# A change to a kernel

A Trainium2 kernel in raw Bass for eight cores. Each change is traced through the code before it is run; then its result is given, and at the end why.

## The inputs

From the reference program:

~~~python
D_MODEL = 1024
BATCH = 32
SEQ = 2048
DEPTH = 1
N_META = 16
D_CONV = D_MODEL
CONV_WIDTH = 3
GLA_HEADS = 4
DK = D_MODEL // 2
DV = D_MODEL
HEAD_K = DK // GLA_HEADS
HEAD_V = DV // GLA_HEADS
GATE_RANK = 16
GATE_NORMALIZER = 16.0
CHUNK = 64
EPS = 1e-6
IN_SPLITS = (D_CONV, D_CONV, D_CONV, D_CONV, DK, DK, DV, DV, GATE_RANK, GATE_RANK, D_MODEL, D_MODEL)
N_IN = sum(IN_SPLITS)
kernel_name = "hybrid_gated_shortconv_bigla_block"
def setup_inputs(seed: int = 0) -> dict:
    key = jax.random.key(seed)
    ks = jax.random.split(key, 16)
    nrm = lambda k, shape, scale: jax.random.normal(k, shape, jnp.float32) * scale
    return {
        "x": nrm(ks[0], (BATCH, SEQ, D_MODEL), 1.0),
        "meta_tokens": nrm(ks[1], (N_META, D_MODEL), 1.0),
        "norm_pre": 1.0 + nrm(ks[2], (DEPTH, D_MODEL), 0.05),
        "w_in": nrm(ks[3], (DEPTH, D_MODEL, N_IN), D_MODEL ** -0.5),
        "conv_w": nrm(ks[4], (DEPTH, CONV_WIDTH, D_CONV), CONV_WIDTH ** -0.5),
        "w_gate_fwd": nrm(ks[5], (DEPTH, GATE_RANK, DK), GATE_RANK ** -0.5),
        "b_gate_fwd": nrm(ks[6], (DEPTH, DK), 0.1),
        "w_gate_bwd": nrm(ks[7], (DEPTH, GATE_RANK, DK), GATE_RANK ** -0.5),
        "b_gate_bwd": nrm(ks[8], (DEPTH, DK), 0.1),
        "gla_norm": 1.0 + nrm(ks[9], (DEPTH, HEAD_V), 0.05),
        "w_out_conv": nrm(ks[10], (DEPTH, D_CONV, D_MODEL), D_CONV ** -0.5),
        "w_out_gla": nrm(ks[11], (DEPTH, DV, D_MODEL), DV ** -0.5),
        "w_merge_out": nrm(ks[12], (DEPTH, D_MODEL, D_MODEL), D_MODEL ** -0.5),
        "norm_post": 1.0 + nrm(ks[13], (DEPTH, D_MODEL), 0.05),
    }
~~~

## The kernel

This version passes the check below. Parts that the changes do not touch are left out, as marked.

~~~python
import numpy as np
import ml_dtypes
from contextlib import ExitStack
import concourse.bass as bass
import concourse.mybir as mybir
from concourse.bass_utils import run_bass_kernel_spmd
F32 = mybir.dt.float32
BF16 = mybir.dt.bfloat16
U16 = mybir.dt.uint16
AF = mybir.ActivationFunctionType
ALU = mybir.AluOpType
N_CORES = 8
D = 1024
SEQ = 2048
# ... lines 15 to 42 left out
W_TOTAL = _o
class Op:
    __slots__ = ("eng", "fn", "deps", "sig", "need", "semkey", "idx", "end")
    def __init__(self, eng, fn, semkey=None):
        self.eng = eng
# ... lines 48 to 51 left out
        self.semkey = semkey
# ... lines 53 to 56 left out
DMA_LAT = 2.0
XBAR_LAT = 3.5
DMA_RATE = 240e3
class Sched:
# ... lines 61 to 66 left out
        self.free = {e: 0.0 for e in self.ENGS}
# ... lines 68 to 71 left out
    def add(self, eng, fn, reads=(), writes=(), semkey=None, extra=(), cost=0.1, table=None, nbytes=0, lat=DMA_LAT):
        op = Op(eng, fn, semkey)
# ... lines 74 to 89 left out
        if eng == "pe":
            deps = {d: None for d in deps if not (d.eng == "pe" and d.semkey is None)}
# ... lines 92 to 94 left out
        for d in op.deps:
            e = d.end + (LAT if (d.eng != eng or d.semkey is not None) else 0.0)
# ... lines 97 to 101 left out
        if self.starts is not None:
            slack = ready
            if eng == "pe":
                for d in op.deps:
                    if d.semkey is None and d.end + MARGIN > slack:
                        slack = d.end + MARGIN
            self.starts.append((eng, slack, t))
        if semkey is not None:
# ... lines 110 to 157 left out
        self.free, self.table = self.saved
    def finalize(self):
        for e in self.ENGS:
            for op in self.ops[e]:
                best = {}
                keep = []
                for d in op.deps:
                    if d.semkey is not None:
# ... lines 166 to 171 left out
        for e in self.ENGS:
            c = 0
            for op in self.ops[e]:
                if op.semkey is None and op.need:
# ... lines 176 to 179 left out
        for e in self.ENGS:
            for op in self.ops[e]:
                if op.semkey is not None:
                    cnt[op.semkey] = cnt.get(op.semkey, 0) + 1
                    op.sig = (("dma", op.semkey), 16 * cnt[op.semkey])
                    dma_ops.append(op)
        for op in dma_ops:
            if op.semkey in self.shared_all:
                op.sig = (("dma", op.semkey), 16 * cnt[op.semkey])
        self.dma_keys = list(cnt.keys())
    def emit(self, eng, e, sems):
        waited = {}
        for op in self.ops[eng]:
# ... lines 193 to 197 left out
            for s, v in need.items():
                if waited.get(s, 0) >= v:
# ... lines 200 to 205 left out
            if op.semkey is not None:
# ... lines 207 to 216 left out
        self.after = after
class ListScheduler:
    def __init__(self, S, state):
        self.S = S
        self.state = state
        self.chains = {}
        self.order = []
# ... lines 224 to 236 left out
        S = self.S
# ... lines 238 to 240 left out
        before = dict(S.free)
# ... lines 242 to 261 left out
    def run(self):
        pos = {c: 0 for c in self.order}
        left = sum(len(c) for c in self.chains.values())
        while left:
            best = None
            for c in self.order:
# ... lines 268 to 280 left out
            assert best is not None, [(c, self.chains[c][pos[c]].name, [a for a in self.chains[c][pos[c]].after if a not in self.done])
                                      for c in self.order if pos[c] < len(self.chains[c])]
            _, c, it = best
            it.fn()
            if it.name is not None:
                self.done.add(it.name)
            pos[c] += 1
            left -= 1
TOL = 0.02
PRESS, PWEIGHT = 4.0, 1.0
BACKLOG = 3.0
GRAN = 256
# ... lines 293 to 299 stand in the diff
    meta_d = din("meta", [16, D])
    w_d = din("w_all", [W_TOTAL // 256, 256])
    gpre_d = din("gpre_bc", [128, D])
    gpost_d = din("gpost_bc", [128, D])
# ... lines 304 to 310 left out
    y_d = nc.dram_tensor("y", [NB, SEQ, D], F32, kind="ExternalOutput").ap()
    wsc_d = nc.dram_tensor("wsc", [W_TOTAL // 256, 256], BF16, kind="Internal").ap()
    wst_d = nc.dram_tensor("wst", [24 * 128 * 8, 256], BF16, kind="Internal").ap()
    smeta_d = nc.dram_tensor("smeta", [4, 128, 256], F32, kind="Internal").ap()
    es = ExitStack()
    def sb(name, shape, dt):
        return es.enter_context(nc.sbuf_tensor("sb_" + name, list(shape), dt))
# ... lines 318 to 324 stand in the diff
    class Buf:
        def __init__(self, region, off, size):
            self.region = region
            self.off = off
            self.size = size
        def __call__(self, dt=BF16, a=0, n=None, p=None):
            es_ = 4 if dt == F32 else 2
            if n is None:
                n = self.size // es_ - a
            o = self.off + a * es_
            p0, p1 = p if p is not None else (0, 128)
            ap = REG[self.region][p0:p1, o // 2:(o + n * es_) // 2]
            if dt != BF16:
                ap = ap.bitcast(dt)
            return ap, [(self.region, g) for g in range(o // GRAN, (o + n * es_ - 1) // GRAN + 1)]
# ... lines 340 to 353 left out
    pmeta = sb("pmeta", [128, 8], BF16)
    phalo = sb("phalo", [128, 8], BF16)
    psp = [es.enter_context(nc.psum_tensor(f"ps{i}", [128, 1024], F32)) for i in range(4)]
    psb = [psp[i // 2][:, (i % 2) * 512:(i % 2) * 512 + 512] for i in range(8)]
# ... lines 358 to 365 stand in the diff
        def free_n(ap):
            n = 1
            for d in ap.shape[1:]:
# ... lines 369 to 372 left out
        def nps(hold=False):
            best = None
            for i in range(8):
# ... lines 376 to 378 left out
                t = max([S.last_w[k].end if k in S.last_w else 0.0] + [r.end for r in S.readers.get(k, ())])
# ... lines 380 to 387 left out
        def npk():
            best = None
            for i in range(8):
# ... lines 391 to 393 left out
                t = max([S.free["pe"]] + [S.last_w[k].end if k in S.last_w else 0.0] + [r.end for r in S.readers.get(k, ())])
# ... lines 395 to 443 left out
        def ecost(eng, n, fast):
            if eng == "pool":
                return 0.15 + 2.17e-3 * n
            return 0.15 + (0.52e-3 if fast else 1.04e-3) * n
        def tt(eng, out, a, b, op, r, w):
            S.add(eng, lambda e: e.tensor_tensor(out=out, in0=a, in1=b, op=op), r, w,
                  cost=ecost(eng, free_n(out), narrow(out, a, b)))
# ... lines 451 to 456 left out
        def cp(eng, out, in_, r, w, scale=None):
# ... lines 458 to 471 left out
        def dma(q, out, in_, r, w, semkey, nbytes):
            return S.add(q, lambda e: e.dma_start(out=out, in_=in_), r, w, semkey=semkey, nbytes=nbytes)
        def dtr(out, in_, r, w, semkey, nbytes):
            return S.add("sp", lambda e: e.dma_start_transpose(out, in_), r, w, semkey=semkey, nbytes=nbytes, lat=XBAR_LAT)
# ... lines 476 to 481 left out
        def wsrc(t, blk):
            off, cols, _ = BLK_OFF[blk]
            return t[off // 256:(off + 128 * cols) // 256, :].rearrange("(p a) n -> p (a n)", p=128)
        def wcols(blk):
            return 1024 if blk[0] == "S" else 512 if blk[0] == "Y" else BLK_OFF[blk][1]
        def ssrc(pair, z):
            return wst_d[pair * 1024:(pair + 1) * 1024, :].rearrange("(p a) n -> p (a n)", p=128)[:, z * 1024:(z + 1) * 1024]
        class WPool:
            def __init__(self, name, bufs):
                self.name = name
                self.bufs = bufs
                self.seq = []
                G["wf", name] = tuple(range(len(bufs)))
            def reserve(self, blk, after=()):
                n = len(self.seq)
                first = blk[0] not in "SY" and blk not in first_use
                first_use.add(blk)
                self.seq.append((blk, first))
                put("W" + self.name, lambda: self.load(n), None,
                    [("SA", 0, {"W1": 1, "V": 2, "W2": 3}[self.name])] if n == 0 else after)
                return (self, n)
            def ap(self, n):
                cols = wcols(self.seq[n][0])
                return self.bufs[G["ws", self.name, n]](BF16, 0, cols)
            def load(self, n):
                if not G["wf", self.name]:
                    raise NotReady()
                blk, first = self.seq[n]
                s = G["wf", self.name][0]
                G["wf", self.name] = G["wf", self.name][1:]
                G["ws", self.name, n] = s
                ap, k = self.ap(n)
                if blk[0] == "S":
                    _, pair, z = blk
                    dma("sp", ap, ssrc(pair, z), [("wst", pair, z)], k, ("w", self.name, s), 1 << 18)
                elif blk[0] == "Y":
                    dma("sp", ap, wsrc(wsc_d, blk[1])[:, 512:1024], [("wsc", blk[1])], k, ("w", self.name, s), 1 << 17)
                elif first:
                    dma("pool", ap, wsrc(w_d, blk), [], k, ("wc", self.name, s), 512 * BLK_OFF[blk][1])
                else:
                    dma("sp", ap, wsrc(wsc_d, blk), [("wsc", blk)], k, ("w", self.name, s), 256 * BLK_OFF[blk][1])
            def buf(self, n):
                if ("ws", self.name, n) not in G:
                    raise NotReady()
                return self.bufs[G["ws", self.name, n]]
            def rel(self, n):
                blk, first = self.seq[n]
                ap, k = self.ap(n)
                s = G.pop(("ws", self.name, n))
                if first:
# ... lines 532 to 538 stand in the diff
        def rel(h):
            h[0].rel(h[1])
        uT = [Buf("uT", k * 4096, 4096) for k in range(8)]
        onT = [Buf("onT", h * 8192, 8192) for h in range(4)]
        kraw, qraw = Buf("AT", 0, 2 * KB), Buf("AT", 2 * KB, 2 * KB)
        e1 = Buf("AT", 4 * KB, 8 * KB)
        ccb = [Buf("CS", i * 2048, 2048) for i in range(2)]
        pvb = [Buf("CS", 4096 + i * 2304, 2304) for i in range(2)]
        tcb = [Buf("CS", 8704 + i * 2048, 2048) for i in range(2)]
        szb = [Buf("CS", 12800 + i * 1024, 1024) for i in range(2)]
        p7junk = Buf("TB", 0, 2048)
        ta = [Buf("CS", z * 2048, 2048) for z in range(2)]
        tb2 = [Buf("CS", 4096 + z * 2048, 2048) for z in range(2)]
        sdA = [Buf("CS", 8192 + z * 2048, 2048) for z in range(3)]
        def sdL(dt):
# ... lines 554 to 560 stand in the diff
        SBs = [Buf("OS", 3072 + i * 512, 512) for i in range(5)]
        KTf = Buf("KT", 0, 2 * KB)
        KTb = [Buf("OS", 5632, 512), Buf("OS", 6144, 512), Buf("CS", 15872, 512)]
        SM = [Buf("CS", 14848 + i * 512, 512) for i in range(2)]
# ... lines 565 to 572 stand in the diff
        usA = [Buf("TF", 0, 2048), Buf("KT", 0, 2048)]
        metax = Buf("CS", 0, 4096)
        metau = Buf("CS", 4096, 2048)
        def proj(h, coff, M, t0, n, bank, bk, po=0):
            wb = wbuf(h)
            for k in range(8):
                w_ap, wkk = wb(BF16, k * 128 + coff, M)
                u_ap, uk = uT[k](BF16, t0, n)
                mm(bank[po:po + M, 0:n], w_ap, u_ap, k == 0, k == 7, wkk + uk, bk)
        def sq_stat(xv, xk, u_ap, u_k, np_=128):
            ms, msk = nstat()
            act(u_ap, xv, AF.Square, xk, msk + u_k, scale=1.0 / 32.0, accum=ms[0:np_, 0:1])
            return ms, msk
        def rsqrt(out, in_, eps, n, r, w, np_=128):
            ts("pool", out, in_, eps, 1.0, ALU.add, ALU.mult, r, w)
            S.add("pool", lambda e: e.tensor_tensor(out=out, in0=out, in1=cst[0:np_, 0:n], op=ALU.pow), w + ["cst"], w, cost=0.6)
# ... lines 589 to 605 left out
        def load_x0(i):
            xv, xk = xst[i](F32)
# ... lines 608 to 619 left out
        for (dst, src, key) in [(smask[:], smask_d, "smask"), (convw[:], convw_d, "convw"), (maskb[:], maskb_d, "maskb"),
                                (glag[:], glag_d, "glag")]:
# ... lines 622 to 680 left out
        def meta_ktr():
# ... lines 682 to 684 left out
            t_ap, t_k = ktm(BF16, 0, 128, p=(0, 16))
# ... lines 686 to 694 left out
        def meta_state(hd):
# ... lines 696 to 698 left out
            t_ap, t_k = ktm(BF16, 0, 128, p=(0, 16))
# ... lines 700 to 735 left out
        def gates(H):
            pairs = [npair(), npair()]
# ... lines 738 to 756 left out
        def expo(H, d, q):
            e_ap, e_k = e1(F32, d * 1024, 1024)
            o_ap, o_k = H.qin(d) if q else H.kin(d)
# ... lines 760 to 763 left out
        def gmul(H, d, q):
            o_ap, o_k = H.qin(d) if q else H.kin(d)
# ... lines 766 to 794 left out
        def f_tr(H):
            s_ap, s_k = H.kin(0)
            o_ap, o_k = KTf(BF16)
# ... lines 798 to 832 left out
        def b_T(H, u):
            n0 = 6 - 2 * (u % 4)
            s_ap, s_k = H.kin(1, n0 * 128, 256)
            o_ap, o_k = KTb[u % 3](BF16)
# ... lines 837 to 861 left out
        def b_O(H, u):
# ... lines 863 to 879 left out
            for z in range(2):
                o_ap, o_k = ON[(H.hd * 8 + u) % 3](BF16, (1 - z) * 256, 256)
# ... lines 882 to 886 left out
        def b_M(H, u):
            bank, bk, ms, msk = G.pop(("bo", u))
            for z in range(2):
                o_ap, o_k = ON[(H.hd * 8 + u) % 3](BF16, (1 - z) * 256, 256)
                ts("dve", o_ap, bank[:, z * 256:(z + 1) * 256], ms[:, 2 + z:3 + z], None, ALU.mult, ALU.bypass, bk + msk, o_k)
            drop(bk)
        def b_X(H, u):
            n0 = 6 - 2 * (u % 4)
            s_ap, s_k = ON[(H.hd * 8 + u) % 3](BF16)
            o_ap, o_k = onT[H.hd](BF16, (H.half * 8 + n0) * 256, 512)
            dtr(o_ap.rearrange("p (c k) -> p c k", c=4), s_ap, s_k, o_k, ("ox", (H.hd * 8 + u) % 3), 1 << 17)
        def onv(j, t, n):
            ap, keys = onT[j // 2](BF16, t * 256, n * 256)
            keys = [k for i in range(n) for k in onT[j // 2](BF16, (t + i) * 256 + (j % 2) * 128, 128)[1]]
# ... lines 901 to 906 left out
        def r_mul(j, s):
            bank, bk = G.pop(("rb", j, s))
            o_ap, o_k = onv(j, 4 * s, 4)
            stt(o_ap, bank[:, 0:512].rearrange("p (i k) -> p i k", i=4), glag[:, j % 2:j % 2 + 1], o_ap, ALU.mult, ALU.mult,
                bk + o_k + ["glag"], o_k)
# ... lines 912 to 915 left out
        def tsums(b, hh, gates_):
            t0 = hh * 1024
            b11, b12, b21, b22 = uTv(0, t0), uTv(0, t0 + 512), uTv(4, t0), uTv(4, t0 + 512)
            o = []
            for bf in TT:
                ap, k = bf(BF16)
                o.append((ap.rearrange("p (k t) -> p k t", k=4), k))
# ... lines 923 to 933 stand in the diff
            tt("dve", S2[0], S1[0], x1, ALU.subtract, S1[1] + xk1, S2[1])
            tt("dve", S4[0], x2, S2[0], ALU.subtract, xk2 + S2[1], S4[1])
            tt("dve", S3[0], x1, y1, ALU.subtract, xk1 + yk1, S3[1])
# ... lines 937 to 942 stand in the diff
                self.h = [w2.reserve(X), w2.reserve(("S", pair, 0)), w2.reserve(("S", pair, 1)), w2.reserve(("Y", Y))]
                self.bk = {}
            def mul(self, bk, hi, wo, rhs, first):
                bank, bkk = bk
                wb = wbuf(self.h[hi])
# ... lines 948 to 953 left out
            def tt(self, i):
                return lambda k: TT[i](BF16, k * 512, 512)
            def keep(self, bk, z):
                o_ap, o_k = self.sd[z](F32)
                act(o_ap, bk[0][:, 0:512], AF.Copy, bk[1], o_k)
# ... lines 959 to 962 left out
            def p1(self):
                a = self.bank("a", True)
                self.mul(a, 0, 0, self.u(0, 0), True)
                self.keep(a, 0)
            def p5(self):
# ... lines 968 to 980 stand in the diff
                rel(self.h[0])
                self.done(0, 0, a)
            def p3(self):
# ... lines 984 to 987 left out
            def p7(self):
                b_ = self.bank("b")
                self.mul(b_, 2, 512, self.tt(2), False)
                rel(self.h[2])
                self.total(1, b_, self.sd[2])
            def p4(self):
                b_ = self.bank("b")
                self.mul(b_, 3, 0, self.tt(3), False)
                rel(self.h[3])
                self.done(1, 0, b_)
            def units(self, me, names):
                return {p: (fn, names.get(p, ("sv",) + me + (p,)), [("TT", me[0], me[1], ti)] if ti is not None else [])
                        for p, fn, ti in (("p1", self.p1, None), ("p5", self.p5, 0), ("p6", self.p6, 1), ("p2", self.p2, None),
                                          ("p3", self.p3, None), ("p7", self.p7, 2), ("p4", self.p4, 3))}
        def ycT(hh, j):
            if hh == 1 and j < 2:
                return Buf("ycX", j * 2048, 2048)
            return Buf("ycT", j * 2048, 2048)
        def conv_units(b, hh, j, r=None):
            t0 = hh * 1024
# ... lines 1008 to 1014 stand in the diff
                for k in range(8):
                    w_ap, wkk = wb(BF16, k * 128, 128)
                    u_ap, uk = uT[k](BF16, 1024, 1)
# ... lines 1018 to 1024 left out
            def cc(s):
                bank, bk = nps()
                proj(hs["cc"], 0, 128, t0 + s * 512, 512, bank, bk)
                o_ap, o_k = ccb[s](F32)
                act(o_ap, bank[:, 0:512], AF.Copy, bk, o_k)
                if s == 1:
                    if hh == 0:
                        bank, bk = halo(hs["cc"])
                        sx, sxk = nstat()
# ... lines 1034 to 1041 stand in the diff
                c_ap, c_k = ccb[s](F32)
                o_ap, o_k = pv(BF16, 1 + s * 512, 512)
                tt("dve", o_ap, bank[:, 0:512], c_ap, ALU.mult, bk + c_k, o_k)
                if s == 1:
                    if hh == 0:
                        bank, bk = halo(hs["cx"])
                        sx, sxk = G.pop(("sx", me))
                        r_ap, r_k = pv(BF16, 1025, 1)
# ... lines 1050 to 1058 stand in the diff
                if hh == 0:
                    cp("pool", l_ap, pmeta[:, j:j + 1], [("pm", j)], l_k)
                    e_ap, e_k = pv(BF16, 1024, 1)
                    cp("pool", phalo[:, j:j + 1], e_ap, e_k, [("ph", j)])
                else:
                    cp("pool", l_ap, phalo[:, j:j + 1], [("ph", j)], l_k)
                    r_ap, r_k = pv(BF16, 1025, 1)
                    mset("pool", r_ap, 0.0, r_k)
            def tap(s, x):
                t_ap, t_k = tcb[s](F32)
                a_ap, a_k = pv(BF16, x + s * 512, 512)
                if x == 1:
                    act(t_ap, a_ap, AF.Copy, a_k + ["convw"], t_k, scale=convw[:, j, 1:2])
                else:
                    stt(t_ap, a_ap, convw[:, j, x:x + 1], t_ap, ALU.mult, ALU.add, a_k + ["convw"] + t_k, t_k)
            def z(s):
                bank, bk = nps()
# ... lines 1076 to 1082 stand in the diff
                z_ap, z_k = szb[s](BF16)
                tt("pool", t_ap, t_ap, z_ap, ALU.mult, t_k + z_k, t_k)
            def cb(s):
                bank, bk = nps()
                proj(hs["cb"], 0, 128, t0 + s * 512, 512, bank, bk)
                t_ap, t_k = tcb[s](F32)
# ... lines 1089 to 1097 stand in the diff
                put("C", lambda s=s: tap(s, 1))
                put("C", lambda s=s: tap(s, 0))
                put("C", lambda s=s: tap(s, 2))
            for s in range(2):
                put("C", lambda s=s: zmul(s), ("zm", me, s), [("z", me, s)])
            edge = [("ST", b, 8)] if hh == 0 else []
            return ([(lambda s=s: cc(s), None, edge if s else []) for s in range(2)] +
                    [(lambda s=s: cx(s), ("cx", me, s), edge if s else []) for s in range(2)],
                    [(lambda s=s: z(s), ("z", me, s), []) for s in range(2)],
                    [(lambda s=s: cb(s), ("cb", me, s), [("zm", me, s)]) for s in range(2)], hs.get("r"))
        def conv7(b, j):
            me = (b, 1, j)
            pv = pvb[j % 2]
            state = {}
            def times(out, a, b_, eng=None):
                eng = eng or min(("pool", "dve"), key=lambda e: max(S.free[e], S.free["pe"]) + ecost(e, 512, False))
                tt(eng, out[0], a[0], b_[0], ALU.mult, a[1] + b_[1], out[1])
            def done1(f, s, bk):
                if f == 0:
                    o_ap, o_k = ccb[0](F32)
                    act(o_ap, bk[0][:, 0:512], AF.Copy, bk[1], o_k)
                else:
                    times(pv(BF16, 1, 512), (bk[0][:, 0:512], bk[1]), ccb[0](F32), "dve")
                drop(bk[1])
            def total1(f, bk, part):
                dst = ccb[1] if f == 0 else part
                d, p_ = dst(F32), part(F32)
                tt("dve", d[0], bk[0][:, 0:512], p_[0], ALU.add, bk[1] + p_[1], d[1])
                if f == 1:
                    times(pv(BF16, 513, 512), d, ccb[1](F32))
            def done2(f, s, bk):
# ... lines 1129 to 1132 left out
                else:
                    G["cb", me] = bk
            def total2(f, bk, part):
                d, p_ = part(F32), part(F32)
                tt("dve", d[0], bk[0][:, 0:512], p_[0], ALU.add, bk[1] + p_[1], d[1])
                if f == 0:
                    z_ap, z_k = szb[1](BF16)
                    act(z_ap, d[0], AF.Silu, d[1], z_k)
            def edges():
                l_ap, l_k = pv(BF16, 0, 1)
# ... lines 1143 to 1151 stand in the diff
                    stt(t_ap, a_ap, convw[:, j, x:x + 1], t_ap, ALU.mult, ALU.add, a_k + ["convw"] + t_k, t_k)
            def zmul(s):
                t_ap, t_k = tcb[s](F32)
                z_ap, z_k = szb[s](BF16)
                tt("pool", t_ap, t_ap, z_ap, ALU.mult, t_k + z_k, t_k)
            def cb(s):
                out = ycT(1, j)(BF16, s * 512, 512)
                if s:
                    times(out, sdC[2](F32), tcb[1](F32))
                else:
                    bk = G.pop(("cb", me))
# ... lines 1163 to 1172 stand in the diff
            put("C", lambda: cb(0), ("cb", me, 0), [("sv", b, 1, j, "z", "p4")])
            g1 = Seven(8 + j, ("cc", j), ("cx", j), 1024, sdB, done1, total1)
            g2 = Seven(16 + j, ("z", j), ("cb", j), 1024, sdC, done2, total2)
            u1 = g1.units((b, 1, j, "c"), {"p4": ("cx", me, 1)})
            u2 = g2.units((b, 1, j, "z"), {"p2": ("z", me, 0), "p3": ("z", me, 1)})
            if j > 2:
                last = (b, 1, j - 1)
                for p, a in (("p2", ("zm", last, 0)), ("p3", ("zm", last, 1)), ("p5", ("cb", last, 1))):
                    u2[p][2].append(a)
            return u1, u2
        def r_items(b, h, j, qs):
            def unit(q):
                r_unit(h, j, q)
                G["rn", j] = G.get(("rn", j), 0) + 1
                if G["rn", j] == 4:
                    G["rn", j] = 0
                    rel(h)
            for q in qs:
                put("RM", lambda q=q: r_mul(j, q), ("rm", b, j, q),
                    [("r", b, j, q), ("X", b, j // 2, 7 - 2 * q), ("X", b, j // 2, 6 - 2 * q)])
            return [(lambda q=q: unit(q), ("r", b, j, q), [("X", b, j // 2, 7 - 2 * q), ("X", b, j // 2, 6 - 2 * q)]) for q in qs]
        def phase1(b):
            prev = lambda s, half: (b, s, half - 1) if half else ((b, s - 1, 1) if s else (b - 1, 3, 1))
            vh = kh = qh = None
            for s in range(5):
                for half in range(2):
# ... lines 1199 to 1211 left out
                        tiles = lambda blk: [("ST", b, half * 8 + 4 * blk + 3)]
# ... lines 1213 to 1298 left out
                    if s > 0:
# ... lines 1300 to 1302 left out
                        for u in range(half * 4, half * 4 + 4):
                            first = [("P", b, s - 1, 1, 3), ("qm", b, s - 1, 1, 1)]
                            if u == 0:
                                put("BS", lambda H=H: b_T(H, 0), None, first)
                            put("BS", lambda H=H, u=u: b_S(H, u), None, first + ([("O", b, s - 1, int(u < 6), u - 2)] if u >= 2 else []))
                            if u < 7:
                                Hn = Half(s - 1, int(u < 3))
                                put("BS", lambda H=Hn, u=u: b_T(H, u + 1))
                            put("BS", lambda H=H, u=u: b_P(H, u), ("Pb", b, s - 1, u),
                                [("O", b, s - 1, int(u < 5), u - 1)] if u else [])
                            aft = [("Pb", b, s - 1, u)]
                            pu = (b, s - 1, u - 3) if u >= 3 else (b, s - 2, u + 5)
                            if pu[1] >= 0:
                                aft.append(("X",) + pu)
                            elif b:
                                aft.append(("X", b - 1, 3, u + 5))
                            put("BO", lambda H=H, u=u: b_O(H, u), ("O",) + me + (u,), aft)
                            put("BN", lambda u=u: b_N(u), ("N", b, s - 1, u), [("O",) + me + (u,)])
                            put("BM", lambda H=H, u=u: b_M(H, u), ("M", b, s - 1, u), [("N", b, s - 1, u)])
                            put("BX", lambda H=H, u=u: b_X(H, u), ("X", b, s - 1, u), [("M", b, s - 1, u)])
            return late
        def stage6(b, hh, late=()):
            t0 = hh * 1024
            plain = b == 0 and hh == 0
            def tanh(dst, in_, r):
                a_ap, a_k = dst(F32)
                act(a_ap, in_, AF.Tanh, r, a_k, scale=0.5)
            def gate(h, d, s, n, hx=None):
                bank, bk = nps()
# ... lines 1332 to 1338 stand in the diff
                tanh((ta, tb2)[f][s], bk[0][:, 0:512], bk[1])
                drop(bk[1])
            def total(f, bk, part):
                dst = (ta, tb2)[f][1]
                d_ap, d_k = dst(F32)
                s_ap, s_k = part(F32)
                tt("dve", d_ap, bk[0][:, 0:512], s_ap, ALU.add, bk[1] + s_k, d_k)
                tanh(dst, d_ap, d_k)
            def outp(h, d, s, n, src):
                bank, bk = nps()
                wb = wbuf(h)
                for c in range(8):
                    w_ap, wkk = wb(BF16, c * 128, 128)
                    y_ap, yk = src(c, s)
                    mm(bank[:, 0:512], w_ap, y_ap, c == 0, c == 7, wkk + yk, bk)
                a_ap, a_k = (ta if n == "oc" else tb2)[s](F32)
                stt(a_ap, a_ap, 1.0, bank[:, 0:512], ALU.add, ALU.mult, bk + a_k, a_k)
                if n == "og":
# ... lines 1357 to 1368 stand in the diff
                if hh == 0:
                    tsums(b, 1, [[("sv", b, 0, 7, p) if p != "p4" else ("mb", b, 0, 7, 1)] for p in ("p5", "p6", "p7", "p4")])
            for d in range(8):
                units = {}
                if plain:
                    hm = {n: w2.reserve((n, d)) for n in ("ma", "mb")}
                    for n in ("ma", "mb"):
                        for s in range(2):
                            units[n, s] = (lambda n=n, s=s, d=d, hm=hm: gate(hm[n], d, s, n, hm["ma"]), (n, b, hh, d, s), [])
                else:
                    sv = Seven(d, ("ma", d), ("mb", d), t0, sdB if hh else sdA, done, total)
                    units.update(sv.units((b, hh, d), {"p4": ("mb", b, hh, d, 1)}))
                    if hh and d == 0:
                        units["p1"][2].extend([("cb", (b, 1, 7), 0), ("cb", (b, 1, 7), 1)])
                ho = {n: w1.reserve((n, d)) for n in ("oc", "og")}
# ... lines 1384 to 1396 stand in the diff
        def cast_wo(d):
            off = BLK_OFF["wo", 0][0] // 256
            src = lambda t: t[off:off + 128 * 32, :].rearrange("(p a) n -> p a n", p=128)[:, 4 * d:4 * d + 4, :]
            dma("pool", src(wsc_d), src(w_d), [], [("wsc", "wo", d)], ("woc", d), 3 << 18)
# ... lines 1401 to 1411 stand in the diff
                    for d in range(8):
                        m_ap, m_k = mT[d](BF16, il * 128, 128)
                        w_ap, w_k = woB(BF16, d * 1024 + h2 * 512, 512)
                        mm(pair[:, h2 * 512:(h2 + 1) * 512], m_ap, w_ap, d == 0, d == 7, m_k + w_k, bk)
                ms, msk = nstat()
                o_ap, o_k = p7junk(BF16)
                act(o_ap, pair[:, :], AF.Square, bk0 + bk1, msk + o_k, scale=1.0 / 32.0, accum=ms[:, 0:1])
                G["s7", b, hh, il] = (pair, bk0 + bk1, ms, msk)
            def norm(il):
                _, _, ms, msk = G["s7", b, hh, il]
# ... lines 1422 to 1439 stand in the diff
                me = (b, hh, il)
# ... lines 1441 to 1450 stand in the diff
            ap, keys = onT[z](F32, 0, 1024)
            xnext.append((ap, keys))
        def s0_items(b):
# ... lines 1454 to 1459 left out
            def load(i):
                ap, keys = buf(i)
                dma("sp", ap, x_d[b, i * 128:(i + 1) * 128, :], [], keys, ("xn", bufno[i]), 1 << 19)
# ... lines 1463 to 1471 left out
            for i in range(16):
                if b == 0:
                    if i >= 8:
                        put("L", lambda i=i: load_x0(i), ("L", b, i), [("SA", b, i - 5)])
                    aft = [("L", b, i)] if i >= 8 else []
                else:
                    a = [("SC", b, max(z for z in range(i) if bufno[z] == bufno[i]))] if i >= 4 else []
                    a.append(("mb", b - 1, 1, i - 2, 1) if 2 <= i < 8 else ("og", b - 1, 0, 7, 1))
                    put("L", lambda i=i: load(i), ("L", b, i), a)
                    aft = [("L", b, i)]
                    if i < 8:
                        aft.append(("P", b - 1, 3, 1, 3))
                    else:
                        aft.append(("oc", b - 1, 1, 7, 1))
                nu = 4 if b == 0 else 2
                if i >= nu:
                    aft.append(("ST", b, i - nu))
                put("SA", lambda i=i: sa(i), ("SA", b, i), aft)
                put("SB", lambda i=i: sbf(i), ("SB", b, i), [("SA", b, i)])
                put("SC", lambda i=i: sc(i), ("SC", b, i), [("SB", b, i)])
                aft = [("SC", b, i)]
                if b:
                    aft.append(("mb", b - 1, int(i >= 8), 7, 1))
                put("ST", lambda i=i: s0_tr(us(i), i, b > 0), ("ST", b, i), aft)
        s0_items(0)
        put("L", lambda: const(gpost[:], gpost_d, "gpost"))
        for b in range(NB):
            late = phase1(b)
            if b == 0:
                for d in range(8):
                    put("LW", lambda d=d: cast_wo(d), None, [("cb", (0, 0, d), 1)])
            put("LW", lambda b=b: load_wo(b), None, [("O", b, 3, 0, 7)])
            stage6(b, 0, late)
            t7 = stage7(b, 0)
            if b + 1 < NB:
                s0_items(b + 1)
            pend = None
# ... lines 1509 to 1521 stand in the diff
            if t7:
                put("D2", *t7.pop(0))
            put("D2", *pend["p4"])
            for t in t7:
                put("D2", *t)
            stage6(b, 1)
            for t in stage7(b, 1):
                put("D2", *t)
        LS.run()
        S.add("sp", None, [], [], extra=G["out"])
    S = Sched()
# ... lines 1533 to 1535 left out
    for e in ("pe", "act", "dve", "pool", "sp"):
        sems[("eng", e)] = es.enter_context(nc.semaphore(f"s_{e}"))
    for i, k in enumerate(S.dma_keys):
        sems[("dma", k)] = es.enter_context(nc.semaphore(f"d_{i}"))
    with nc.Block() as block:
# ... lines 1541 to 1553 left out
        def _(e):
            S.emit("sp", e, sems)
# ... lines 1556 to 1608 left out
def kernel(**inputs):
    NB = inputs["x"].shape[0] // N_CORES
# ... lines 1611 to 1617 left out
~~~

## The check

Each version is built for the chip and then run in the instruction-level simulator with its race detector on. The run must end, and the outputs must be finite and agree with the reference within bounds. A version can fail by a data race, a semaphore race, a deadlock, NaN or inf, wrong values, a read of memory that it has not written, or a refusal by the build. The simulator fills memory that was never written with NaN and refuses most reads of bytes that still belong to an earlier tile.

## Change 1, to the kernel above

~~~diff
--- before.py
+++ after.py
@@ -293,7 +293,7 @@
 def gran(off, n):
     return [("A", g) for g in range(off // GRAN, (off + n - 1) // GRAN + 1)]
 def build_program(NB):
-    nc = bass.Bass("TRN2", target_bir_lowering=False)
+    nc = bass.Bass("TRN2", target_bir_lowering=False, dynamic_dma_scratch_size=4096)
     def din(name, shape, dt=F32):
         return nc.dram_tensor(name, list(shape), dt, kind="ExternalInput").ap()
     x_d = din("x", [NB, SEQ, D])
@@ -318,7 +318,7 @@
     KB = 1024
     REG = {}
     for name, size in [("uT", 32 * KB), ("onT", 32 * KB), ("ycT", 16 * KB), ("ycX", 4 * KB), ("GR", 48 * KB),
-                       ("AT", 12 * KB), ("CS", 16 * KB), ("W1", 3 * 2048), ("W2", 5 * 2048), ("V", 4 * KB),
+                       ("AT", 12 * KB), ("CS", 16 * KB), ("W1", 3 * 2048), ("W2", 8 * 2048), ("V", 4 * KB),
                        ("TF", 2 * KB), ("TB", 2 * KB), ("OS", 6656), ("KT", 2 * KB),
                        ("MT", 1280)]:
         REG[name] = sb(name, [128, size // 2], BF16)
@@ -358,8 +358,8 @@
     def program(S):
         G = {"st": 0, "held": ()}
         LS = ListScheduler(S, [G])
-        for c in ("M", "BO", "BS", "BX", "RM", "BM", "BN", "EM", "ES2", "ES3", "ES", "EN", "C", "SC", "SB", "SA", "ST", "F2", "F1", "WW1", "WV", "WW2",
-                  "LW", "L", "TT", "D1", "D2"):
+        for c in ("M", "BO", "BS", "BX", "RM", "BM", "BN", "EM", "ES3", "ES", "EN", "C", "SC", "SB", "SA", "ST", "F2", "F1", "WW1", "WV", "WW2",
+                  "LW", "L", "TT", "SW", "D1", "D2"):
             LS.chain(c)
         def put(chain, fn, name=None, after=()):
             LS.chain(chain).append(Item(fn, name, tuple(after)))
@@ -532,7 +532,7 @@
                     dma("sp", wsrc(wsc_d, blk), ap, k, [("wsc", blk)], ("wb", self.name, s), 256 * BLK_OFF[blk][1])
                 G["wf", self.name] = G["wf", self.name] + (s,)
         w1 = WPool("W1", [Buf("W1", i * 2048, 2048) for i in range(3)])
-        w2 = WPool("W2", [Buf("W2", i * 2048, 2048) for i in range(5)])
+        w2 = WPool("W2", [Buf("W2", i * 2048, 2048) for i in range(8)])
         wv = WPool("V", [Buf("V", 0, 4096)])
         def wbuf(h):
             return h[0].buf(h[1])
@@ -554,7 +554,7 @@
             return lrT[:, :].bitcast(dt), [("lr", 0), ("lr", 1)]
         sdB = [Buf("OS", z * 2048, 2048) for z in range(3)]
         sdC = [sdB[0], sdB[1], sdL]
-        wtmp = {"m": [Buf("CS", 8192, 2048), Buf("CS", 10240, 2048)], "c": [Buf("onT", 28 * KB + z * 2048, 2048) for z in range(2)]}
+        wtmp = [Buf("CS", 8192, 2048), Buf("CS", 10240, 2048)]
         TT = [Buf("AT", 0, 4096), Buf("AT", 4096, 4096), Buf("AT", 8192, 4096), Buf("V", 0, 4096)]
         TF = [Buf("TF", i * KB, KB) for i in range(2)]
         TB = [Buf("TB", i * KB, KB) for i in range(2)]
@@ -565,8 +565,7 @@
         ON = [Buf("OS", i * KB, KB) for i in range(3)]
         mT = [Buf("GR", 16 * KB + d * 2048, 2048) for d in range(8)]
         woB = Buf("GR", 0, 16 * KB)
-        xres = [[Buf(r, o + i * 4096, 4096) for i in range(2)] for r, o in (("GR", 32 * KB), ("ycT", 0))]
-        yout = [[Buf(r, o + i * 4096, 4096) for i in range(2)] for r, o in (("GR", 40 * KB), ("ycT", 8 * KB))]
+        yout = [[Buf(r, o + i * 4096, 4096) for i in range(4)] for r, o in (("GR", 32 * KB), ("ycT", 0))]
         xst = [Buf("onT", i * 4096, 4096) for i in range(8)] + [Buf("GR", i * 4096, 4096) for i in range(8)]
         usX = [Buf("ycX", i * 2048, 2048) for i in range(2)]
         usY = [Buf("ycT", (6 + i) * 2048, 2048) for i in range(2)]
@@ -923,11 +922,8 @@
             for i, (dst, x, y) in enumerate([(o[0], b12, b11), (o[1], b22, o[0]), (o[2], b22, b12), (o[3], b21, o[1])]):
                 put("TT", lambda dst=dst, x=x, y=y: tt("dve", dst[0], x[0], y[0], ALU.subtract, x[1] + y[1], dst[1]),
                     ("TT", b, hh, i), gates_[i])
-        def sums_w(hx, hy, pair, tmp):
-            x1, xk1 = wbuf(hx)(BF16, 0, 512)
-            x2, xk2 = wbuf(hx)(BF16, 512, 512)
-            y1, yk1 = wbuf(hy)(BF16, 0, 512)
-            y2, yk2 = wbuf(hy)(BF16, 512, 512)
+        def sums_w(X, Y, pair, tmp):
+            (x1, xk1), (x2, xk2), (y1, yk1), (y2, yk2) = [w_(BF16, o, 512) for w_ in (X, Y) for o in (0, 512)]
             S1, S2 = tmp[0](BF16, 0, 512), tmp[0](BF16, 512, 512)
             S4, S3 = tmp[1](BF16, 0, 512), tmp[1](BF16, 512, 512)
             tt("dve", S1[0], y1, y2, ALU.add, yk1 + yk2, S1[1])
@@ -937,6 +933,20 @@
             for z, bf in enumerate(tmp):
                 ap, k = bf(BF16)
                 dma("sp", ssrc(pair, z), ap, k, [("wst", pair, z)], ("ws", z), 1 << 18)
+        def pair_sums(pairs):
+            fetch = [[Buf("AT", o + z * 2048, 2048) for z in range(2)] for o in (0, 8192)]
+            tmp = [Buf("AT", 4096 + z * 2048, 2048) for z in range(2)]
+            def load(n):
+                for z in range(2):
+                    ap, k = fetch[n % 2][z](BF16)
+                    dma("sp", ap, wsrc(wsc_d, pairs[n][1 + z]), [("wsc", pairs[n][1 + z])], k, ("wf", n % 2, z), 1 << 18)
+            def sums(n):
+                sums_w(*fetch[n % 2], pairs[n][0], tmp)
+            for n in range(len(pairs) + 1):
+                if n < len(pairs):
+                    put("SW", lambda n=n: load(n), None, [("qm", 0, 3, 1, 1)] if n == 0 else ())
+                if n:
+                    put("SW", lambda n=n: sums(n - 1), ("SW", n - 1))
         class Seven:
             def __init__(self, pair, X, Y, t0, sd, done, total):
                 self.t0, self.sd, self.done, self.total = t0, sd, done, total
@@ -968,13 +978,13 @@
                 e = self.bank("e", True)
                 self.mul(e, 1, 0, self.tt(0), True)
                 self.keep(e, 2)
+                rel(self.h[1])
             def p6(self):
                 b_ = self.bank("b", True)
                 self.mul(b_, 1, 512, self.tt(1), True)
                 s_ap, s_k = self.sd[0](F32)
                 tt("dve", b_[0][:, 0:512], b_[0][:, 0:512], s_ap, ALU.add, b_[1] + s_k, b_[1])
                 self.keep(b_, 1)
-                rel(self.h[1])
             def p2(self):
                 a = self.bank("a")
                 self.mul(a, 0, 512, self.u(4, 0), False)
@@ -1008,7 +1018,6 @@
             pv = pvb[j % 2]
             hs = {n: w2.reserve((n, j if n != "r" else r)) for n in (("cc", "cx", "z", "cb") if r is None else ("cc", "cx", "r", "z", "cb"))}
             me = (b, hh, j)
-            own = b == 0 and hh == 0
             def halo(h):
                 bank, bk = nps()
                 wb = wbuf(h)
@@ -1034,8 +1043,7 @@
                         n = 2 if b == 0 else 1
                         act(sx[:, 0:n], bank[:, 0:n], AF.Copy, bk, sxk)
                         G["sx", me] = (sx, sxk)
-                    if not own:
-                        rel(hs["cc"])
+                    rel(hs["cc"])
             def cx(s):
                 bank, bk = nps()
                 proj(hs["cx"], 0, 128, t0 + s * 512, 512, bank, bk)
@@ -1050,9 +1058,6 @@
                         tt("dve", r_ap, bank[:, 0:1], sx[:, 0:1], ALU.mult, bk + sxk, r_k)
                         if b == 0:
                             tt("dve", pmeta[:, j:j + 1], bank[:, 1:2], sx[:, 1:2], ALU.mult, bk + sxk, [("pm", j)])
-                    if own:
-                        sums_w(hs["cc"], hs["cx"], 8 + j, wtmp["c"])
-                        rel(hs["cc"])
                     rel(hs["cx"])
             def edges():
                 l_ap, l_k = pv(BF16, 0, 1)
@@ -1076,7 +1081,7 @@
                 proj(hs["z"], 0, 128, t0 + s * 512, 512, bank, bk)
                 z_ap, z_k = szb[s](BF16)
                 act(z_ap, bank[:, 0:512], AF.Silu, bk, z_k)
-                if s == 1 and not own:
+                if s == 1:
                     rel(hs["z"])
             def zmul(s):
                 t_ap, t_k = tcb[s](F32)
@@ -1089,9 +1094,6 @@
                 o_ap, o_k = ycT(hh, j)(BF16, s * 512, 512)
                 tt("dve", o_ap, bank[:, 0:512], t_ap, ALU.mult, bk + t_k, o_k)
                 if s == 1:
-                    if own:
-                        sums_w(hs["z"], hs["cb"], 16 + j, wtmp["c"])
-                        rel(hs["z"])
                     rel(hs["cb"])
             put("C", edges, None, [("cx", me, 1)])
             for s in range(2):
@@ -1143,9 +1145,9 @@
                 cp("pool", l_ap, phalo[:, j:j + 1], [("ph", j)], l_k)
                 r_ap, r_k = pv(BF16, 1025, 1)
                 mset("pool", r_ap, 0.0, r_k)
-            def tap(s, x):
-                t_ap, t_k = tcb[s](F32)
-                a_ap, a_k = pv(BF16, x + s * 512, 512)
+            def tap(x):
+                t_ap, t_k = Buf("CS", 8704, 4096)(F32)
+                a_ap, a_k = pv(BF16, x, 1024)
                 if x == 1:
                     act(t_ap, a_ap, AF.Copy, a_k + ["convw"], t_k, scale=convw[:, j, 1:2])
                 else:
@@ -1163,10 +1165,8 @@
                     times(out, (bk[0][:, 0:512], bk[1]), tcb[0](F32), "dve")
                     drop(bk[1])
             put("C", edges, None, [("cx", me, 1)])
-            for s in range(2):
-                for x in (1, 0, 2):
-                    put("C", lambda s=s, x=x: tap(s, x))
-            zn = {0: "p2", 1: "p3"}
+            for x in (1, 0, 2):
+                put("C", lambda x=x: tap(x))
             for s in range(2):
                 put("C", lambda s=s: zmul(s), ("zm", me, s), [("z", me, s)])
             put("C", lambda: cb(1), ("cb", me, 1), [("sv", b, 1, j, "z", "p7")])
@@ -1332,7 +1332,7 @@
                 proj(h, 0, 128, t0 + s * 512, 512, bank, bk)
                 tanh((ta if n == "ma" else tb2)[s], bank[:, 0:512], bk)
                 if s == 1 and n == "mb":
-                    sums_w(hx, h, d, wtmp["m"])
+                    sums_w(wbuf(hx), wbuf(h), d, wtmp)
                     rel(hx)
                     rel(h)
             def done(f, s, bk):
@@ -1357,12 +1357,16 @@
                     t_ap, t_k = ta[s](F32)
                     m_ap, m_k = mT[d](BF16, s * 512, 512)
                     tt("pool", m_ap, t_ap, a_ap, ALU.add, t_k + a_k, m_k)
-                if s == 1:
+                G["on", n, d] = G.get(("on", n, d), 0) + 1
+                if G["on", n, d] == 2:
+                    G["on", n, d] = 0
                     rel(h)
             ysrc = lambda c, s: ycT(hh, c)(BF16, s * 512, 512)
             osrc = lambda c, s: onv(c, hh * 8 + 4 * s, 4)
             if plain:
-                tsums(b, 1, [[("mb", 0, 0, 7, 1)]] * 4)
+                pairs = [q for j in range(2, 8) for q in ((8 + j, ("cc", j), ("cx", j)), (16 + j, ("z", j), ("cb", j)))]
+                pair_sums(pairs)
+                tsums(b, 1, [[("mb", 0, 0, 7, 1), ("SW", len(pairs) - 1)]] * 4)
             else:
                 if hh == 0:
                     tsums(b, 0, [[("qm", b, 3, 1, 1), ("v", b, 3, 1, 3)]] * 4)
@@ -1384,13 +1388,13 @@
                 for n in ("oc", "og"):
                     for s in range(2):
                         units[n, s] = (lambda n=n, s=s, d=d, ho=ho: outp(ho[n], d, s, n, ysrc if n == "oc" else osrc),
-                                       (n, b, hh, d, s), [("rm", b, 7, 0)] if n == "og" else [])
+                                       (n, b, hh, d, 1 - s if n == "og" and not plain else s), [("rm", b, 7, 0)] if n == "og" else [])
                 if plain:
                     order = [("ma", 0), ("ma", 1), ("oc", 0), ("oc", 1), ("mb", 0), ("mb", 1), ("og", 0), ("og", 1)]
                 else:
-                    order = ["p1", "p5", "p6", "p2", "p3", ("oc", 0), "p7", ("oc", 1), "p4", ("og", 0), ("og", 1)]
+                    order = ["p1", "p6", "p5", "p2", "p3", ("oc", 0), "p7", ("oc", 1), "p4", ("og", 1), ("og", 0)]
                 for o in order:
-                    if d == 0 and o == ("og", 0):
+                    if d == 0 and o == order[-2]:
                         for it in late:
                             put("D2", *it)
                     put("D2", *units[o])
@@ -1401,11 +1405,9 @@
         def load_wo(b):
             ap, k = woB(BF16)
             dma("sp", ap, wsrc(wsc_d, ("wo", 0)), [("wsc", "wo", d) for d in range(8)], k, ("wo",), 1 << 21)
+        def base_after(b, hh, il):
+            return [("oc", b, 0, il, 1)] if hh else [("M", b, il // 2, 4 * (il % 2) + 2)]
         def stage7(b, hh):
-            def ldx(il):
-                i = hh * 8 + il
-                xv, xk = xres[hh][il % 2](F32)
-                dma("sp", xv, x_d[b, i * 128:(i + 1) * 128, :], [], xk, ("x7", hh, il % 2), 1 << 19)
             def tile(il):
                 pair, bk0, bk1 = npair()
                 for h2, bk in enumerate((bk0, bk1)):
@@ -1422,18 +1424,17 @@
                 rsqrt(ms[:, 1:2], ms[:, 0:1], 4.0 * EPS, 1, msk, msk)
             def scale(il):
                 pair, bk, ms, msk = G.pop(("s7", b, hh, il))
-                o_ap, o_k = yout[hh][il % 2](F32)
+                o_ap, o_k = yout[hh][il % 4](F32)
                 stt(o_ap, pair[:, :], ms[:, 1:2], gpost[:], ALU.mult, ALU.mult, bk + msk + ["gpost"], o_k)
                 drop(bk)
-            def add(il):
-                yv, yk = yout[hh][il % 2](F32)
-                xv, xk = xres[hh][il % 2](F32)
-                eng = min(("pool", "dve"), key=lambda e: max(S.free[e], S.free["pe"]) + ecost(e, 1024, False))
-                tt(eng, yv, yv, xv, ALU.add, yk + xk, yk)
+            def base(il):
+                i = hh * 8 + il
+                dma("sp", y_d[b, i * 128:(i + 1) * 128, :], x_d[b, i * 128:(i + 1) * 128, :], [], [("y", b, i), ("yb", i % 4)], ("yb", i % 4), 1 << 20)
             def store(il):
                 i = hh * 8 + il
-                yv, yk = yout[hh][il % 2](F32)
-                op = dma("sp", y_d[b, i * 128:(i + 1) * 128, :], yv, yk, [], ("y", hh, il % 2), 1 << 19)
+                yv, yk = yout[hh][il % 4](F32)
+                op = S.add("pool", lambda e: e.dma_start(out=y_d[b, i * 128:(i + 1) * 128, :], in_=yv, accum_op=ALU.add),
+                           yk + [("y", b, i)], [("y", b, i)], semkey=("y", hh, il % 4), nbytes=1 << 20)
                 G["out"] = G.get("out", ()) + (op,)
             tiles = []
             for il in range(8):
@@ -1441,10 +1442,9 @@
                 tiles.append((lambda il=il: tile(il), ("t7",) + me, []))
                 put("EN", lambda il=il: norm(il), ("n7",) + me, [("t7",) + me])
                 put("EM", lambda il=il: scale(il), ("m7",) + me,
-                    [("n7",) + me] + ([("st", b, hh, il - 2)] if il >= 2 else []))
-                put("ES", lambda il=il: ldx(il), ("lx",) + me, [("ad", b, hh, il - 2)] if il >= 2 else [("oc", b, 1, 7, 1)] if hh else [("O", b, 2, 0, 7)])
-                put("ES2", lambda il=il: add(il), ("ad",) + me, [("m7",) + me, ("lx",) + me])
-                put("ES3", lambda il=il: store(il), ("st",) + me, [("ad",) + me])
+                    [("n7",) + me] + ([("st", b, hh, il - 4)] if il >= 4 else []))
+                put("ES", lambda il=il: base(il), ("lx",) + me, base_after(b, hh, il))
+                put("ES3", lambda il=il: store(il), ("st",) + me, [("m7",) + me, ("lx",) + me])
             return tiles
         xnext = []
         for z in range(4):
@@ -1509,13 +1509,13 @@
             n = 0
             for j in range(2, 8):
                 for g in conv7(b, j):
-                    for p in ("p1", "p5", "p6"):
+                    for p in ("p1", "p6", "p5", "p2"):
                         put("D2", *g[p])
                     if pend is not None:
                         put("D2", *pend["p4"])
                     if n % 3 < 2 and t7:
                         put("D2", *t7.pop(0))
-                    for p in ("p2", "p3", "p7"):
+                    for p in ("p3", "p7"):
                         put("D2", *g[p])
                     pend = g
                     n += 1
~~~

### Trace

1. Hunks in order.
- a. `dynamic_dma_scratch_size=4096`.
- b. Region `W2` grows from 5 to 8 slots of 2048 B.
- c. Chain `ES2` is removed and `SW` added.
- d. `w2` gets 8 bufs.
- e. `wtmp` keeps only the two `CS` bufs.
- f. `xres` is removed. `yout` becomes 4×4096 B at `GR` 32 KB and at `ycT` 0.
- g. `sums_w` takes `Buf`s.
- h. New `pair_sums`: `fetch` at `AT` 0..4096 and 8192..12288, `tmp` at 4096..8192, semkeys `("wf", n % 2, z)`.
- i. `rel(self.h[1])` moves from `p6` to `p5`.
- j. The `own` paths leave `conv_units`.
- k. The `conv7` taps become 1024 wide.
- l. `gate` passes `wbuf(...)`.
- m. `outp` releases on a count of 2.
- n. `pair_sums` covers j=2..7, and `tsums` is gated on `("SW", 11)`.
- o. The `og` names are swapped and the order changed; `late` goes before `order[-2]`.
- p. `base` copies x to y in DRAM; `store` accumulates from the Pool queue.
- q. The `D2` order becomes p1, p6, p5, p2.

2. Space (a, b, d, f). `W2` adds 6144 B. The scratch is set to 4096 B; the Trainium skill, "SBUF — State Buffer", gives a 16 KiB carveout, so 12288 B are freed. The net is 6144 B more room. `yout[0]` spans `GR` 32768..49152 of 49152 B. `yout[1]` spans `ycT` 0..16384 of 16384 B. Both end at the region edge, and `il % 4` indexes 0..3.

3. Pool DMAs against the smaller ring. The Trainium skill, "Debugging Trainium Hangs", warns that too many descriptors for the carveout hang the Pool queue. `store` moves 128 rows of 4096 B. `cast_wo` moves 128 rows of 4×256 contiguous elements. First-use loads move 128 contiguous rows. How the builder checks these against 4096 B is not printed, so this risk stays open.

4. `pair_sums` data. `pairs` holds (10, cc2, cx2), (18, z2, cb2), … (15, cc7, cx7), (23, z7, cb7), 12 entries. `conv7` runs j=2..7 with `Seven(8 + j …)` and `Seven(16 + j …)`, so it needs exactly 10..15 and 18..23. Pairs 0..7 still come from `gate`. Pairs 8, 9, 16, 17 lose their writer, and no printed line reads them. In `sums_w`, the comprehension yields X[0:512], X[512:], Y[0:512], Y[512:], the old x1, x2, y1, y2, with z=0 as X.

5. Is `wsc` written before `load(n)` reads it? The writer is `rel` under `if first`, key `("wsc", blk)`. `load(0)` waits only on `("qm", 0, 3, 1, 1)`; loads 1..11 follow in chain order. If a load were added before that `rel`, it would read unwritten DRAM. The `conv_units` calls for b=0, hh=0 lie in lines left out. The printed gate `("cb", (0, 0, d), 1)` on `cast_wo` shows they exist for d=0..7. Their place relative to the last `qm` is not printed. Chain `SW` has to pass eleven loads before it reaches cb7, and `stage6` reads `ycT(0, c)` for all c with no gate on `cb`. Both suggest the units are early `D2` work. Nothing printed shows a violation.

6. `AT` ownership. `kraw`, `qraw` and `e1` live in `AT`. The gate `("qm", b, 3, 1, 1)` also frees `AT` for `tsums(b, 0)`, and the granule keys order readers before new writers. Chain order: load0, load1, sums0, load2, sums1, …, load11, sums10, sums11. `load2` into `fetch[0]` follows `sums0` and takes a write-after-read wait on its reads. `sums1` writes `tmp` after the two stores of `sums0`, through keys `k`. `TT` overwrites `AT` only after `("SW", 11)`. All `S` loads of `conv7` are less directly gated.

7. Do the `("S", pair, z)` loads follow the sums? They sit in chain `WW2` behind the eight ma/mb pairs of plain `stage6`, with no `SW` gate. With 8 slots, mb7 holds a slot until `("mb", 0, 0, 7, 1)`. Group (10): X, S0, S1, Y take four slots and group (18) takes more. Slots free as d=4..7 retire, so pair 10 is fetched around d=5. Further groups need releases at p5 and p2, and p6 needs `("TT", 0, 1, 1)`, which needs `("SW", 11)`. At most pairs 10 and 18 load early. These are `sums(0)` and `sums(1)`, ready just after the last `qm`, and `SW` precedes `D2` in the chain list. The order holds unless the scheduler delays `SW` through most of `stage6`.

8. Semaphores. `("wf", p, z)` is reused at n and n+2, with the DVE reads of trip n in between. `("ws", z)` is now used by `gate` (`CS` bufs) and by `SW` (`AT` bufs) in the same period. Question: can two be in flight? In the old code `wtmp["m"]` and `wtmp["c"]` shared the key but in separate phases. Now a `gate` store of pair d reads `CS` 8192 and writes `("wst", d, z)`. An `SW` store reads `AT` 4096 and writes `("wst", 10+, z)`. They share no key.

9. Following that. `op.sig` is `16 * cnt`. Suppose SW store A gets 16m and gate store B gets 16(m+1). The next `sums` waits ≥16m before rewriting `tmp`. The Trainium skill, "DMA: Bandwidth & Descriptors", states that HWDGE completion is not FIFO per issuing engine and that a shared semaphore can be filled by the later DMA. B waits on DVE for its own sums. That orders B after A only if a DVE instruction ahead of B's sums had waited for A, and the one that does is the next SW `sums`. Sequence sums_n, gate sums, sums_n+1 on DVE leaves A and B unordered. Likewise gate sums, then sums_n: the SW store does not wait for the gate store. Any interleaving therefore yields an adjacent unordered pair. Overlap is expected: `SW` is 12 trips of about 4 µs from the last `qm`, while `gate` needs only `uT` and weights. Lines 72–92 of `add` are left out; whether they chain ops of one semkey is not printed. The author's extra key `("yb", i % 4)` in `base` serializes one semkey by hand, which points to no automatic chaining.

10. `Seven` (i, q). p6 and p5 both read `h[1]`; p5 is now last in both orders and releases it. p6 reads `sd[0]` from p1 only. p2 moves ahead of the pending p4. Banks e, a, b of this group and b of the pending one are held at p2, which then drops a; `tile` needs a pair out of 8. For `z` groups, p2 waits on `("zm", last, 0)`, which needs the earlier cx p4. That p4 is already put. `done2` at p2 with f=0 writes `szb[0]`, and `done1` at p2 writes `ccb[0]`, which the pending p4 reads only if that is a `c` group. The groups alternate c, z, so they do not clash. `sdB[0]`, `sdB[1]` are shared, but p1 and p6 preceded the pending p4 already, and p4 reads no `sd`.

11. Taps (k). `CS` 8704..12800 is `tcb[0]` plus `tcb[1]`, 1024 fp32. The read at x=2 ends at element 1026 of 1152.

12. `og` (m, o). Executed last is s=0, named 1, so waiters on `("og", …, 1)` still wait for both. The release comes on the second use.

13. Output (p). `base` writes `("y", b, i)`, and `store` reads and writes it after `lx`, so the accumulate follows the copy. The accumulate is issued from Pool, as required. `("y", hh, il % 4)` is reused after `scale` waits on the earlier store.

14. Forecast. The strongest fault is the shared `("ws", z)` semaphore between `gate` and `SW` stores. It depends on the two overlapping in batch 0 and on no hidden chaining. The ring size and the timing of the `wsc` reads rank below it. A semaphore race is expected first.

Verdict before the run: it fails with a semaphore race (chance of passing: 42 in 100).

### Result

The version failed with a semaphore race.

~~~text
SemaphoreRace: SP (I-35090) increments semaphore 196:d_91 from 64 to 80 and is not ordered after DVE (I-25874)'s wait for it >= 64, which can be met by SP (I-35067) (incremented it to 64) and also by this update: on hardware the wait may pass after either.
~~~

## Trying a fix

Step 9 found this: DVE I-25874 likely waits for the fourth `("ws", z)` store, SP I-35067 reaching 64, while the other stream's fifth, SP I-35090, raises d_91 to 80 unordered. The `gate` and `SW` stores need separate semaphores; keying by `tmp`'s region supplies them.

~~~diff
--- before.py
+++ after.py
@@ -933,5 +933,5 @@
             for z, bf in enumerate(tmp):
                 ap, k = bf(BF16)
-                dma("sp", ssrc(pair, z), ap, k, [("wst", pair, z)], ("ws", z), 1 << 18)
+                dma("sp", ssrc(pair, z), ap, k, [("wst", pair, z)], ("ws", bf.region, z), 1 << 18)
         def pair_sums(pairs):
             fetch = [[Buf("AT", o + z * 2048, 2048) for z in range(2)] for o in (0, 8192)]
~~~

The `CS` and `AT` stores now count separately. Within each stream, the next sums wait for the previous store before rewriting the same buffer, and the next store waits for those sums, so its increment is ordered. Two more semaphores are needed; index 196 suggests room below 256. The smaller DMA ring, and `wst` loads that `SW` does not gate directly, remain as possible hidden faults. Chance of passing: 83 in 100.

The patched version passed the check.

The pass bears out that d_91 is a `ws` key, which the try took from left-out lines, and that the fourth and fifth stores counted on it came from different streams. Separate semaphores are one remedy; a wait that orders one stream's stores after the other's would also have served. It is a cure: per region, each store follows sums that waited for the store before it on that buffer. It adds no dependency, keeps the overlap and the whole change, and takes two more semaphores. The ring size and the `wst` order passed with it; the patched version was not run on a chip.

## Why change 1 failed

A count proves a particular store finished only if every increment that the wait did not count is ordered after the wait or after the increments that it counted. In the passing kernel the `own` sums and the `gate` sums likely ran in separate phases, and each store followed DVE writes that had waited for the last store of that buffer. What ordered the first `gate` store after the last `own` store is not shown by the printed lines. On a chip `tmp` could be overwritten while its store still reads it (not run).

The trace in hindsight. Steps 8 and 9 decided it, by the right cause. Step 9 rested on left-out lines of `add` and inferred from `("yb", i % 4)` that one semkey is not chained; the run bears that out. Its "about 4 µs" was a guess. Its "Lines 72–92" is false: lines 72, 73, 90 and 91 are printed, and the lines left out there are 74 to 89 and 92 to 94.

Steps 3, 5 and 7 rested partly on unprinted lines. The patched version keeps the 4096 B scratch, the `wsc` reads and the `S` loads unchanged, so the check accepts them.

To carry over. When a change gives a DMA-issuing helper a second caller with different buffers in the same phase, check that the semaphore key differs per buffer or that the increments are ordered, since two unordered DMAs in flight on one semaphore let either meet a wait.
